# A change to a kernel

A Trainium2 kernel in Tile. Each change is traced through the code before it is run; then its result is given, and at the end why.

## The inputs

From the reference program:

~~~python
D_MODEL = 1024
BATCH = 1
SEQ = 1024
DEPTH = 1
HG_EXPAND = 128
HG_HEADS = D_MODEL // HG_EXPAND
HG_DK = HG_EXPAND
HG_DV = D_MODEL // HG_HEADS
HG_QK = HG_HEADS * HG_DK
HG_WIDTH = HG_HEADS * HG_DV
HG_CHUNK = 64
RET_HEADS = D_MODEL // 256
RET_DK = D_MODEL // RET_HEADS
RET_DV = 2 * RET_DK
RET_QK = RET_HEADS * RET_DK
RET_WIDTH = RET_HEADS * RET_DV
RET_CHUNK = 128
ROPE_BASE = 10000.0
D_FF = 4 * D_MODEL
DEEPNORM_ALPHA = (2 * DEPTH) ** 0.25
DEEPNORM_BETA = (8 * DEPTH) ** -0.25
LN_EPS = 1e-5
HEAD_NORM_EPS = 1e-6
ADA_SCALE = 0.1
IN_SIZES = (HG_QK, HG_QK, HG_WIDTH, HG_WIDTH,
            RET_QK, RET_QK, RET_WIDTH, RET_WIDTH,
            D_MODEL, D_MODEL)
IN_WIDTH = sum(IN_SIZES)
kernel_name = "hgrn2_retention_gated_hybrid_deepnorm_adaln"
_drawn_inputs = setup_inputs
def setup_inputs(seed: int = 0) -> dict:
    key = jax.random.key(seed)
    ks = jax.random.split(key, 20)
    f32 = jnp.float32
    def nrm(k, shape, scale):
        return jax.random.normal(k, shape, f32) * scale
    x = nrm(ks[0], (BATCH, SEQ, D_MODEL), 1.0)
    c = nrm(ks[1], (BATCH, D_MODEL), 1.0)
    positions = jnp.broadcast_to(jnp.arange(SEQ, dtype=jnp.int32), (BATCH, SEQ))
    lb_logits = nrm(ks[2], (DEPTH, HG_QK), 0.5)
    w_ada = nrm(ks[3], (DEPTH, D_MODEL, 6 * D_MODEL), ADA_SCALE * D_MODEL ** -0.5)
    b_ada = nrm(ks[4], (DEPTH, 6 * D_MODEL), 0.01)
    w_in = nrm(ks[5], (DEPTH, D_MODEL, IN_WIDTH), D_MODEL ** -0.5)
    w_pa = nrm(ks[6], (DEPTH, HG_WIDTH, D_MODEL), HG_WIDTH ** -0.5)
    w_pb = nrm(ks[7], (DEPTH, RET_WIDTH, D_MODEL), RET_WIDTH ** -0.5)
    w_o = nrm(ks[8], (DEPTH, D_MODEL, D_MODEL), DEEPNORM_BETA * D_MODEL ** -0.5)
    ln1_g = 1.0 + nrm(ks[9], (DEPTH, D_MODEL), 0.02)
    ln1_b = nrm(ks[10], (DEPTH, D_MODEL), 0.02)
    w_up = nrm(ks[11], (DEPTH, D_MODEL, D_FF), D_MODEL ** -0.5)
    b_up = nrm(ks[12], (DEPTH, D_FF), 0.02)
    w_down = nrm(ks[13], (DEPTH, D_FF, D_MODEL), DEEPNORM_BETA * D_FF ** -0.5)
    b_down = nrm(ks[14], (DEPTH, D_MODEL), 0.02)
    ln2_g = 1.0 + nrm(ks[15], (DEPTH, D_MODEL), 0.02)
    ln2_b = nrm(ks[16], (DEPTH, D_MODEL), 0.02)
    return {"x": x, "c": c, "positions": positions, "lb_logits": lb_logits,
            "w_ada": w_ada, "b_ada": b_ada, "w_in": w_in, "w_pa": w_pa, "w_pb": w_pb,
            "w_o": w_o, "ln1_g": ln1_g, "ln1_b": ln1_b, "w_up": w_up, "b_up": b_up,
            "w_down": w_down, "b_down": b_down, "ln2_g": ln2_g, "ln2_b": ln2_b}
def setup_inputs(seed=0):
    import zlib
    import numpy as np
    out = dict(_drawn_inputs(seed))
    spreads = {}
    factors = {'b_ada': 4.632,
     'ln1_g': 2.721,
     'ln1_b': 2.771,
     'b_up': 4.681,
     'b_down': 18.06,
     'ln2_g': 8.215,
     'ln2_b': 8.181}
    for name, (base, spread) in spreads.items():
        noise = np.random.default_rng([zlib.crc32(name.encode()), seed]).standard_normal(out[name].shape)
        drawn = base * np.exp(spread * noise) if base else spread * noise
        out[name] = __import__('jax').numpy.asarray(drawn.astype(out[name].dtype))
    for name, factor in factors.items():
        out[name] = (out[name] * factor).astype(out[name].dtype)
    return out
~~~

## The kernel

This version passes the check below. Parts that the changes do not touch are left out, as marked.

~~~python
import math
from contextlib import ExitStack
import numpy as np
import concourse.bass as bass
import concourse.tile as tile
from concourse import mybir
F32 = mybir.dt.float32
F32R = mybir.dt.float32r
I32 = mybir.dt.int32
U8 = mybir.dt.uint8
AF = mybir.ActivationFunctionType
ALU = mybir.AluOpType
PSUM = bass.MemoryType.PSUM
DRAM = bass.MemoryType.DRAM
P = 128
T = 1024
D = 1024
KT = D // P
HH = 8
RH = 4
DFF = 4 * D
FT = DFF // P
# ... lines 23 to 25 left out
C_HQ, C_HF, C_HI, C_HG = 0, 1024, 2048, 3072
C_RQ, C_RK, C_RV, C_RG = 4096, 5120, 6144, 8192
C_GA, C_GB = 10240, 11264
B_ADA, B_C, B_G1, B_B1, B_UP, B_LB = 0, 48, 56, 64, 72, 104
N_ROWS = 112
# ... lines 31 to 37 stand in the diff
N_MASK8 = P + 64 + 3 * 384
ADA_ORDER = [(s, g) for s in (S_GATE2, S_GATE1, S_SCALE2, S_SHIFT2) for g in range(4)]
H_DEFER = (3, 8)
H_ORDER = ((("hq", 0), ("hq", 1), ("hf", 0), ("hf", 1), ("hi", 0)), (("hi", 0), ("hq", 0), ("hf", 0), ("hq", 1), ("hf", 1)))
def constants():
# ... lines 43 to 50 left out
    lg = np.log1p(-np.exp2(np.float32(-5.0) - np.arange(RH, dtype=np.float32))).astype(np.float32)
# ... lines 52 to 60 left out
    for n, s in enumerate(H_SIZES):
        o = P + 64 + 192 * n
        half, quad = j // s % 4, j // (4 * s) == r // (2 * s)
        m[:, o:o + 64] = (half == r // s % 2 * 2) & quad
        m[:, o + 64:o + 128] = (half == 1) & quad
        m[:, o + 128:o + 192] = (half == 0) & quad
    return c, m
def weave(a, b, na, nb):
    da = db = False
    ia = ib = 0
    while not (da and db):
        if not da and (db or ia * nb <= ib * na):
            ia += 1
            da = next(a, a) is a
        elif not db:
            ib += 1
            db = next(b, b) is b
# ... lines 78 to 84 stand in the diff
    def tile(self, shape, dtype=F32, **kw):
        n, size = math.prod(shape[1:]), 1 if dtype == U8 else 4
        full = -(-n * size // LINE) * LINE // size
        if full == n:
            return self.pool.tile(list(shape), dtype, **kw)
        t = self.pool.tile([shape[0], full], dtype, **kw)[:, :n]
        return t if len(shape) == 2 else t.rearrange("p (a b) -> p a b", a=shape[1])
class Trunk:
    def __init__(self, ctx, tc, ins, out):
        self.ctx, self.tc, self.nc, self.i, self.out = ctx, tc, tc.nc, ins, out
# ... lines 95 to 97 left out
    def later(self, steps, fn):
        self.pend.append([steps, fn])
    def tick(self, flush=False):
        for p in self.pend:
            p[0] -= 1
        while self.pend and (flush or self.pend[0][0] <= 0):
            self.pend.pop(0)[1]()
    def uid(self, s):
        self.n += 1
        return f"{s}_{self.n}"
# ... lines 108 to 110 left out
    def ps(self, tag, shape=(P, 512)):
        bufs = {"d": 3, "a": 2, "b": 1, "c": 2}[tag]
        t = self.psum.tile([P, 512], F32, tag="ps_" + tag, bufs=bufs, name=self.uid("ps" + tag))
        return t[:shape[0], :shape[1]]
    def ut(self, dt=F32R, k=4):
        t = self.up.tile([P, 2048], dt, tag="U", bufs=N_LARGE, name=self.uid("U"))
        return t.rearrange("p (k t) -> p k t", k=k)
    def ublk(self, k, half):
        hi, lo = self.cb[("B11", "B12", "B21", "B22")[2 * (k // 4) + half]]
        return hi[:, k % 4], lo[:, k % 4]
    def split(self, hi, lo, src):
        self.nc.scalar.activation(hi, src, AF.Copy)
        self.nc.vector.tensor_tensor(lo, src, hi.bitcast(F32), op=ALU.subtract)
    def mm3(self, out, wh, wl, uh, ul, start, stop, more=False):
        mm = self.nc.tensor.matmul
        r = mm(out, wh, uh, start=start, stop=False, skip_group_check=more)
        mm(out, wh, ul, start=False, stop=False, skip_group_check=more)
        return r, mm(out, wl, uh, start=False, stop=stop, skip_group_check=more)
    def pieces(self, w, r0, c0):
        return [w[r0 + 512 * i:r0 + 512 * i + 512, c0:c0 + 256].rearrange("(k p) c -> p k c", p=P) for i in (0, 1)]
    def spec_T(self, w, r0, c0, key, place=("w", "w")):
        tiles = []
        for t in (0, 1):
            ops = []
            for i in (0, 1):
                src = (lambda a, t=t: a[:, :, t * P:(t + 1) * P])
# ... lines 137 to 142 left out
    def spec_1(self, ap, key, place="w"):
        return [ap], [(key, place, [((lambda d, a=ap: d if len(a.shape) == 2 else d.rearrange("p (k c) -> p k c", k=a.shape[1])), 0, (lambda a: a))])]
# ... lines 145 to 148 left out
    def specs_S(self, groups):
        V = self.nc.vector
        out, blocks = [], []
        for w, c0, key, inter in groups:
            blk = (lambda a, t, inter=inter: a[:, :, t::2] if inter else a[:, :, t * P:(t + 1) * P])
            st = {}
# ... lines 155 to 178 left out
    def build_stream(self, phases, early):
        self.w_tiles = []
        self.w_pcs = []
        for phase, specs in enumerate(phases):
            base = 0
            for pcs, tiles in specs:
                if pcs in ("next", "here"):
# ... lines 186 to 188 left out
                    continue
                base = len(self.w_pcs)
                self.w_pcs += pcs
                for key, place, ops in tiles:
                    self.w_tiles.append((early.get(key, phase), key, place, ops, list(range(base, base + len(pcs)))))
# ... lines 194 to 196 left out
        self.w_next = self.w_split = self.w_load = 0
    def _load_to(self, n):
        while self.w_load < min(n, len(self.w_pcs)):
            self._load(self.w_load)
            self.w_load += 1
# ... lines 202 to 208 stand in the diff
        while self.w_split < min(n, len(self.w_tiles)):
            phase, key, place, ops, ids = self.w_tiles[self.w_split]
            if phase > self.w_phase:
                return
            self._load_to(max(ids) + 3)
            raws = [self.w_raw[i] for i in ids]
            if place == "raw":
                self.w_done[self.w_split] = raws
                self.w_split += 1
                continue
            if place == "s":
                hi = self.sp.tile([P, 4, P], F32R, tag="bh", bufs=6, name=self.uid("bh"))
                lo = self.sp.tile([P, 4, P], F32R, tag="bl", bufs=6, name=self.uid("bl"))
# ... lines 222 to 225 left out
            if place == "U":
                t = self.ut(k=2)
                hi, lo = t[:, 0], t[:, 1]
            else:
                hi = self.wp.tile([P, 1024], F32R, tag="wh", bufs=3, name=self.uid("wh"))
                lo = self.wp.tile([P, 1024], F32R, tag="wl", bufs=3, name=self.uid("wl"))
# ... lines 232 to 235 left out
    def W(self, key, k=8, ahead=2):
        assert self.w_tiles[self.w_next][1] == key, (self.w_tiles[self.w_next][1], key)
        place = self.w_tiles[self.w_next][2]
        self._split_to(self.w_next + 1 + ahead)
        r = self.w_done.pop(self.w_next)
        self.w_next += 1
        if place in ("raw", "s"):
            return r
        hi, lo = r
        v = (lambda x: x.rearrange("p (k c) -> p k c", k=k))
        return v(hi), v(lo)
    def dense_T(self, wh, wl, half, rhs=None, tag="d"):
        rhs = rhs or self.ublk
        pd = self.ps(tag)
        for k in range(KT):
            uh, ul = rhs(k, half)
            self.mm3(pd, wh[:, k], wl[:, k], uh, ul, k == 0, k == KT - 1)
        return pd
    def combine(self, name, f):
        hi, lo = self.ut(), self.ut()
        self.cb[name] = (hi, lo)
        for j in (0, 2):
            self.split(hi[:, j:j + 2], lo[:, j:j + 2], f[:, j:j + 2])
            yield
    def combos(self, Bf, tp):
        V = self.nc.vector
        def sub(out, a, b):
            for j in (0, 2):
                V.tensor_tensor(out[:, j:j + 2], a[:, j:j + 2], b[:, j:j + 2], op=ALU.subtract)
        t1 = Bf["B11"]
        sub(t1, Bf["B12"], t1)
# ... lines 267 to 280 stand in the diff
        wh, wl = self.W(key + (name,), ahead=4)
        uh, ul = self.cb[cb]
        for k in range(4):
            self.mm3(pd, wh[:, k], wl[:, k], uh[:, k], ul[:, k], first and k == 0, k == 3, more=not first)
    def et(self):
        return self.ev.tile([P, 512], F32, tag="e", bufs=self.e_bufs, name=self.uid("e"))
    def keep(self, src):
        t = self.et()
        self.nc.scalar.activation(t, src, AF.Copy)
        return t
    def seven(self, groups):
        V = self.nc.vector
        Z = self.ps("c")
        self.product(Z, groups[0][0], "A12", "B21", True)
        for g, (key, use) in enumerate(groups):
# ... lines 296 to 299 left out
            X = self.ps("d")
# ... lines 301 to 303 left out
            Y = self.ps("a")
# ... lines 305 to 320 left out
    def consts(self):
# ... lines 322 to 327 left out
        rows = self.st.tile([P, P], F32, name="rows")
# ... lines 329 to 343 left out
        sg = self.small[:, 24:32]
        nc.scalar.activation(sg, c, AF.Sigmoid)
        self.cond = self.small[:, 32:40]
        nc.vector.tensor_tensor(self.cond, c, sg, op=ALU.mult)
        self.mod = cp.tile([P, 48], F32, name="mod")
        self.cols = cp.tile([P, P], F32, name="cols")
        self.rows = rows
# ... lines 351 to 364 left out
        self.lb = self.small[:, 56:64]
        nc.vector.tensor_tensor(self.lb, e, e, op=ALU.subtract)
# ... lines 367 to 381 left out
    def start(self):
        nc, i = self.nc, self.i
        st = self.st
# ... lines 385 to 387 left out
        Bf = {b: self.ut(F32) for b in blocks}
# ... lines 389 to 427 left out
        def turn(k, hf):
# ... lines 429 to 434 left out
            nc.scalar.activation(u, pt, AF.Identity,
                                 scale=self.mod[:, S_SCALE1 * 8 + k:S_SCALE1 * 8 + k + 1],
                                 bias=self.mod[:, S_SHIFT1 * 8 + k:S_SHIFT1 * 8 + k + 1])
# ... lines 438 to 443 left out
        wt = [self.W(("gb", 0, 0), ahead=0), self.W(("gb", 0, 1), ahead=0), self.W(("gb", 1, 0), ahead=0)]
        banks = [[self.ps("d"), self.ps("d")], [self.ps("d"), self.ps("a")], [self.ps("a"), self.ps("b")]]
# ... lines 446 to 462 left out
        for j, ((wh, wl), bk) in enumerate(zip(wt, banks)):
            for hf in (0, 1):
                self.mm3(bk[hf], wh[:, k], wl[:, k], *self.ublk(k, hf), False, True)
# ... lines 466 to 468 left out
        return banks, combos
    def start_end(self, banks, combos):
        nc = self.nc
        for m in range(4):
            if m == 3:
                wh, wl = self.W(("gb", 1, 1))
                banks.append([])
# ... lines 476 to 482 stand in the diff
    def use_gate(self, dst, silu):
        def use(m, half, src, bank):
            nc = self.nc
            t = self.et()
            nc.scalar.activation(t, src, AF.Sigmoid)
            if silu:
                nc.vector.tensor_tensor(t, t, src, op=ALU.mult)
            nc.gpsimd.dma_start(dst(m)[:, half * 512:half * 512 + 512], t)
        return use
    def use_turned(self, dst):
        kept = {}
        def use(m, half, src, bank):
            if m == 0:
                kept[half] = src
                return
            V = self.nc.vector
            sl = slice(half * 512, half * 512 + 512)
            pe, po = kept[half], src
            cos, sin = self.cos[:, sl], self.sin[:, sl]
            t = [self.et() for _ in range(3)]
            V.tensor_tensor(t[0], pe, cos, op=ALU.mult)
            V.tensor_tensor(t[1], pe, sin, op=ALU.mult)
            V.tensor_tensor(t[2], po, sin, op=ALU.mult)
            V.tensor_tensor(t[0], t[0], t[2], op=ALU.subtract)
            V.tensor_tensor(pe, po, cos, op=ALU.mult)
            V.tensor_tensor(t[1], t[1], pe, op=ALU.add)
            for e in (0, 1):
                self.nc.gpsimd.dma_start(dst[e * P:(e + 1) * P, sl], t[e])
# ... lines 511 to 522 left out
    def h_cols(self, p, what, hd):
# ... lines 524 to 526 left out
        wh, wl = self.W((what, p, hd))
# ... lines 528 to 532 left out
        for hf in (0, 1):
            sl = slice(hf * 512, hf * 512 + 512)
            pd = self.dense_T(wh, wl, hf)
# ... lines 536 to 541 left out
            else:
                sg = self.hp.tile([P, 512], F32, tag="sg", bufs=2, name=self.uid("sg"))
# ... lines 544 to 547 left out
    def h_values(self, p):
# ... lines 549 to 552 left out
        for t in range(8):
            pd = self.ps("d", (P, 256))
            for k in range(KT):
                wh, wl = w[k // 4]
# ... lines 557 to 562 left out
    def h_rec(self, p, hd):
# ... lines 564 to 568 left out
        V = nc.vector
# ... lines 570 to 583 left out
        X = self.hX
# ... lines 585 to 596 left out
            D2 = self.hp.tile([P, 2 * B], F32, tag=f"D{2 * ln + 1}", bufs=1, name=self.uid("D"))
            D4 = self.hp.tile([P, B], F32, tag=f"D{2 * ln + 2}", bufs=1, name=self.uid("D"))
# ... lines 599 to 627 left out
        for hf in (0, 1):
# ... lines 629 to 649 left out
                    ns = self.hp.tile([P, P], F32, tag="st", bufs=2, name=self.uid("st"))
# ... lines 651 to 661 left out
            rs = self.hp.tile([P, 4], F32, tag="rs", bufs=2, name=self.uid("rs"))
# ... lines 663 to 688 left out
                sg = self.hp.tile([P, 512], F32, tag="gate", bufs=2, name=self.uid("gate"))
# ... lines 690 to 692 left out
    def h_merge(self):
# ... lines 694 to 696 left out
            t = self.wr.tile([P, 1024], F32, tag="raw", bufs=4, name=self.uid("ohr"))
# ... lines 698 to 702 left out
        for m in range(KT):
            wh, wl = self.W(("pa", m // 2, m % 2))
            for hf in (0, 1):
                sl = slice(hf * 512, hf * 512 + 512)
                sg = self.rt("t", (P, 512), 4)
                nc.sync.dma_start(sg, self.ga_d[m][:, sl])
                pd = self.dense_T(wh, wl, hf, rhs)
# ... lines 710 to 712 left out
    def rotary(self):
        nc = self.nc
        V = nc.vector
        MAG = 12582912.0
        TWO_PI = 2.0 * math.pi
        def parts(v, bits):
# ... lines 719 to 732 left out
        W = 256
# ... lines 734 to 738 left out
        for s in range(T // W):
            cs = slice(s * W, (s + 1) * W)
# ... lines 741 to 761 left out
    def rt(self, tag, shape, bufs, dt=F32):
        return self.rp.tile(list(shape), dt, tag="r_" + tag, bufs=bufs, name=self.uid(tag))
    def r_qk(self, h):
        nc, V = self.nc, self.nc.vector
        st = self.rst[h] = {"q": [], "k": [], "kn": []}
        qh, ql = self.ut(), self.ut()
        nh, nl = self.ut(), self.ut()
        for hf in (0, 1):
            sl = slice(hf * 512, hf * 512 + 512)
            for what in ("rq", "rk"):
                res, t = [], []
                for e in (0, 1):
                    t.append(self.rt("t", (P, 512), 4))
                    nc.sync.dma_start(t[e], (self.rq_d if what == "rq" else self.rk_d)[h][e * P:(e + 1) * P, sl])
                    if what == "rq":
                        hi, lo = qh[:, 2 * hf + e], ql[:, 2 * hf + e]
                    else:
                        hi, lo = (self.rt(c, (P, 512), 2, F32R) for c in ("rkh", "rkl"))
# ... lines 780 to 796 left out
    def r_scores(self, h, hf):
        nc = self.nc
        st = self.rst[h]
# ... lines 800 to 802 left out
        for c in range(4):
            cs = slice(c * P, (c + 1) * P)
            for e in (0, 1):
                f, l = self.mm3(pa[:, cs], k[e][0][:, cs], k[e][1][:, cs], q[e][0][:, cs], q[e][1][:, cs], e == 0, e == 1)
                if e == 0 and prev is not None:
                    self.behind(f, prev)
            prev = l
        sf = self.rt("t", (P, 4, P), 4)
        nc.vector.tensor_tensor(sf, pa.rearrange("p (c i) -> p c i", c=4),
                                self.cst[:, K_CAUSAL:K_CAUSAL + P].unsqueeze(1).to_broadcast([P, 4, P]), op=ALU.mult)
        sh, sl = self.rt("sh", (P, 4, P), 2, F32R), self.rt("sl", (P, 4, P), 2, F32R)
        self.split(sh, sl, sf)
        st.setdefault("s", []).append((sh, sl))
# ... lines 816 to 822 stand in the diff
        for k in range(KT):
# ... lines 824 to 831 stand in the diff
        return hi, lo
# ... lines 833 to 839 stand in the diff
        of = [a[:, n] for a in (self.ut(F32), self.ut(F32)) for n in range(4)]
        for b in (0, 1):
            if b == 1:
                w = [self.W(("rv", h, b, 0), k=4), self.W(("rv", h, b, 1), k=4)]
            bs = slice(b * 256, b * 256 + 256)
            G = [self.ps("c", (P, 256)), self.ps("c", (P, 256))]
            gs = None
            v = early if b == 0 else [self.r_v(h, 0, w)]
            for n in range(8):
                if n < 7:
                    if n + 1 == len(v):
                        v.append(self.r_v(h, n + 1, w))
# ... lines 852 to 854 left out
                vh, vl = v[n]
                hf, c = n // 4, n % 4
                cs = slice(c * P, (c + 1) * P)
# ... lines 858 to 870 left out
                pairs = [(sh[:, c, :], vh), (sl[:, c, :], vh), (sh[:, c, :], vl)]
                if n > 0:
                    for e in (0, 1):
                        qh, ql = st["q"][hf][e]
                        gh, gl = gs[e]
                        pairs += [(qh[:, cs], gh), (ql[:, cs], gh), (qh[:, cs], gl)]
                for i, (l, r) in enumerate(pairs):
                    mm(po, l, r, start=i == 0, stop=i == len(pairs) - 1)
                gs = ns
                nc.scalar.activation(of[n][:, bs], po, AF.Copy, scale=self.cst[:, K_OSC + h * 8 + n:K_OSC + h * 8 + n + 1])
                if b == 1:
                    self.r_norm(h, n, of[n])
                self.tick()
# ... lines 884 to 894 stand in the diff
        self.later(4, lambda: self.r_out(h, n, of))
    def r_out(self, h, n, of):
        nc = self.nc
        pb = self.ps("a")
        for e in range(4):
            nc.tensor.transpose(pb[:, e * P:(e + 1) * P], of[:, e * P:(e + 1) * P], self.ident)
        ot = self.rt("ot", (P, 4, P), 2)
        nc.scalar.activation(ot, pb.rearrange("p (e t) -> p e t", e=4), AF.Copy)
        nc.gpsimd.dma_start(self.or_d[h].rearrange("(e p) t -> p e t", p=P)[:, :, n * P:(n + 1) * P], ot)
    def ada_group(self, sec, g):
        raws = self.W(("ada", sec, g))
        acc = self.rp.tile([P, 256], F32, tag="adacc", bufs=4, name=self.uid("acc"))
        for k in range(KT):
            self.ada_step(acc, raws[k // 4][:, k % 4, :], k, k == 0)
        if sec in (S_SHIFT2, S_SCALE2):
            self.later(3, lambda: self.ada_cols(acc, sec, 2 * g, 2, 1.0 if sec == S_SCALE2 else 0.0, self.ps("a", (P, 2))))
        else:
            self.later(3, lambda: self.ada_row(acc, sec, g))
    def ada_row(self, acc, sec, g):
        nc = self.nc
        pr = self.ps("a", (1, 256))
        nc.tensor.matmul(pr, self.ones, acc, start=True, stop=True)
        br = self.rp.tile([1, 256], F32, tag="brow", bufs=2, name=self.uid("brow"))
        nc.sync.dma_start(br, self.i["b_ada"][0:1, sec * D + 256 * g:sec * D + 256 * g + 256])
        nc.vector.scalar_tensor_tensor(br, pr, 1.0, br, op0=ALU.add, op1=ALU.add)
# ... lines 920 to 926 stand in the diff
        for hf in (0, 1):
            sl = slice(hf * 512, hf * 512 + 512)
            nc.vector.tensor_tensor(on[:, sl], on[:, sl], rg[:, sl], op=ALU.mult)
            self.split(o[:, 0, sl], o[:, 1, sl], on[:, sl])
        return o[:, 0], o[:, 1]
    def r_merge_acc(self, h, mp, os, halves, key, ahead):
        nc, V = self.nc, self.nc.vector
        wh, wl = self.W(key, k=4, ahead=ahead)
        for j in (0, 1):
            m = 2 * mp + j
            ms = slice(j * P, (j + 1) * P)
            for hf in halves:
                sl = slice(hf * 512, hf * 512 + 512)
# ... lines 940 to 944 left out
                pd = self.ps("d")
                for e in range(4):
                    self.mm3(pd, wh[:, e, ms], wl[:, e, ms], os[e][0][:, sl], os[e][1][:, sl], e == 0, e == 3)
                ya = self.y[hf](m // 4)[:, m % 4]
                if h == 0:
                    nc.scalar.activation(ya, pd, AF.Copy)
                else:
                    V.tensor_tensor(ya, ya, pd, op=ALU.add)
                if h == RH - 1:
                    V.tensor_tensor(ya, ya, gb, op=ALU.mult)
                    nc.gpsimd.tensor_tensor(ya, ya, y1, op=ALU.add)
    def row(self, pool, ap, tag):
# ... lines 957 to 967 stand in the diff
    def out_proj(self):
        nc, V, i = self.nc, self.nc.vector, self.i
        op = self.op
        s2, h2 = self.mod[:, S_SCALE2 * 8:S_SCALE2 * 8 + 8], self.mod[:, S_SHIFT2 * 8:S_SHIFT2 * 8 + 8]
        g1 = self.row(op, self.g_d[S_GATE1], "g1")
        xts = []
        def x_rows(t):
            xts.append(op.tile([P, D], F32, tag="xt", bufs=2, name=self.uid("xt")))
            nc.sync.dma_start(xts[t], i["x"][t * P:(t + 1) * P, :])
# ... lines 977 to 984 stand in the diff
            RA = self.row(op, i["ln1_g"], "RA")
            RB = self.row(op, i["ln1_b"], "RB")
            V.tensor_scalar(RA, RA, ALPHA, None, op0=ALU.mult)
            for j in range(2):
                js = slice(j * 512, j * 512 + 512)
                tt = op.tile([P, D], F32, tag="zp", bufs=1, name=self.uid("rb"))
                t0, t1 = tt[:, :512], tt[:, 512:]
                nc.sync.dma_start(t0, self.g_d[S_GATE2][:, js].to_broadcast([P, 512]))
                nc.sync.dma_start(t1, i["b_down"][:, js].to_broadcast([P, 512]))
                V.tensor_tensor(t0, t0, t1, op=ALU.mult)
                V.scalar_tensor_tensor(RB[:, js], RB[:, js], ALPHA, t0, op0=ALU.mult, op1=ALU.add)
            return A, B, RA, RB
        def y_parts(t):
            yh = self.wp.tile([P, 8, P], F32R, tag="wh", bufs=3, name=self.uid("yh"))
            yl = self.wp.tile([P, 8, P], F32R, tag="wl", bufs=3, name=self.uid("yl"))
            for q in (0, 1):
                ks = slice(4 * q, 4 * q + 4)
                self.split(yh[:, ks], yl[:, ks], self.y[t // 4](q)[:, :, t % 4 * P:t % 4 * P + P])
            return yh, yl
        ys = y_parts(0)
        for t in range(8):
            yh, yl = ys
            if t < 7:
# ... lines 1008 to 1014 stand in the diff
                for k in range(KT):
# ... lines 1016 to 1024 stand in the diff
                x_rows(t + 2)
            self.tick()
            if t == 0:
                cf = coefs()
            self.later(1, lambda t=t, z=z: self.out_second(t, z, *cf))
            if t == 6:
                self._split_to(self.w_next + 1)
        self.tick(True)
        drain(self.u2)
    def out_second(self, t, z, A, B, RA, RB):
        nc, V = self.nc, self.nc.vector
        hf, tl = t // 4, t % 4
        ts = slice(tl * P, (tl + 1) * P)
# ... lines 1038 to 1040 left out
        for q in (0, 1):
# ... lines 1042 to 1044 left out
            for k in range(4):
                kk = 4 * q + k
                nc.scalar.activation(self.u2f[f"B{q + 1}{hf + 1}"][:, k, ts], pt[:, k * P:(k + 1) * P], AF.Identity,
                                     scale=A[:, kk:kk + 1], bias=B[:, kk:kk + 1])
        zp = self.op.tile([P, D], F32, tag="zp", bufs=1, name=self.uid("zp"))
        V.tensor_tensor(zp, z, RA, op=ALU.mult)
        V.tensor_tensor(zp, zp, RB, op=ALU.add)
        nc.gpsimd.dma_start(self.z2_d[t], zp)
        if t == 3:
            self.u2 = self.second_parts(0)
        elif t > 3:
            next(self.u2, None)
    def second_parts(self, hf):
# ... lines 1058 to 1150 stand in the diff
    k.up = k.pool("u", "left")
    k.cp = k.pool("const", "left")
    k.wr = k.pool("raw", "left")
    k.psum = k.pool("psum", space=PSUM)
    k.dp = k.pool("dram", space=DRAM)
    dt = lambda name, n, rows=P: [k.dp.tile([rows, T], F32, name=f"{name}{j}") for j in range(n)]
    k.oh_d, k.hg_d = dt("oh_d", HH), dt("hg_d", HH)
# ... lines 1158 to 1164 stand in the diff
    w_in = ins["w_in"]
    kept = []
    for p in range(4):
        kept.append((("hg", p), C_HG + 256 * p, k.use_gate(lambda m, p=p: k.hg_d[2 * p + m], True)))
    light = []
    for h in range(RH):
        for j in (0, 1):
            light.append((("rg", h, j), C_RG + 512 * h + 256 * j,
# ... lines 1173 to 1182 left out
    first = [k.spec_T(w_in, 0, C_GB + 256 * m, ("gb", m)) for m in (0, 1)]
# ... lines 1184 to 1191 left out
    for h in range(RH):
        for b in (0, 1):
            plain.append(k.spec_N(w_in, 0, C_RV + 512 * h + 256 * b, ("rv", h, b)))
            for s, g in ADA_ORDER[4 * h + 2 * b:4 * h + 2 * b + 2]:
                c0 = s * D + 256 * g
                pcs = [ins["w_ada"][512 * i:512 * i + 512, c0:c0 + 256].rearrange("(k p) c -> p k c", p=P) for i in (0, 1)]
                plain.append((pcs, [(("ada", s, g), "raw", None)]))
    for m in range(4):
        plain.append(k.spec_T(ins["w_pa"], 0, 256 * m, ("pa", m)))
    for h in range(RH):
        for hv in (0, 1) if h == RH - 1 else (0,):
            for mp in range(4):
                w = ins["w_pb"][512 * h:512 * h + 512, 256 * mp:256 * mp + 256].rearrange("(k p) c -> p k c", p=P)
                plain.append(k.spec_1(w, ("pb", h, mp, hv)))
                if h == RH - 1:
# ... lines 1207 to 1217 stand in the diff
        with ExitStack() as sx:
            k.wp = k.pool("w0", "left", sx)
            with ExitStack() as s:
                k.st = k.pool("start", "right", s)
                begun = k.start()
            k.sp = k.pool("s", "right", sb)
            k.w_phase = 1
            k.start_end(*begun)
        with ExitStack() as se:
            k.ev = k.pool("ev", "left", se)
            k.rp = k.pool("rot", "left", se)
            k.e_bufs = 12
            k.cos = k.rp.tile([P, T], F32, name="cos")
# ... lines 1231 to 1234 left out
    k.wp = k.pool("w", "left", sw)
    k.w_phase = 2
    with ExitStack() as s:
        k.hp = k.pool("h", "right", s)
        drain(k.reload())
        X = k.ut(F32)
# ... lines 1241 to 1244 left out
        k.hq = [k.up.tile([P, 2048], F32, tag="U", bufs=N_LARGE, name=f"hq{j}")[:, :1536].rearrange("p (w b) -> p w b", w=3)
                for j in (0, 1)]
# ... lines 1247 to 1256 left out
        for _ in k.h_merge():
            k.tick()
    k.wo = []
    with ExitStack() as sy:
# ... lines 1261 to 1275 left out
        with ExitStack() as s:
            k.op = k.pool("op", "right", s)
            k.out_proj()
    with ExitStack() as sh:
        k.w_phase = 3
        k.sp = k.pool("s2", "right", sh)
        with ExitStack() as s:
            k.tp = k.pool("tf", "right", s)
            drain(k.second_parts(1))
            k.up_plain()
            drain(k.combos(k.u2f, k.tp))
        sw.close()
# ... lines 1288 to 1297 stand in the diff
    import concourse.bacc as bacc
    from concourse.bass_utils import run_bass_kernel_spmd
    nc = bacc.Bacc("TRN2", target_bir_lowering=False, num_devices=1)
    arrays, aps = {}, {}
    def put(name, a):
        a = np.ascontiguousarray(a)
        arrays[f"in_{name}"] = a
        aps[name] = nc.dram_tensor(f"in_{name}", a.shape, mybir.dt.from_np(a.dtype), kind="ExternalInput").ap()
    for name in _INS:
        a = np.asarray(inputs[name])
        if name == "x" or name.startswith("w_"):
            a = a.reshape(a.shape[1:])
# ... lines 1310 to 1319 left out
~~~

## The check

Each version is built for the chip and then run in the instruction-level simulator with its race detector on. The run must end, and the outputs must be finite and agree with the reference within bounds. A version can fail by a data race, a semaphore race, a deadlock, NaN or inf, wrong values, a read of memory that it has not written, or a refusal by the build. The simulator fills memory that was never written with NaN and refuses most reads of bytes that still belong to an earlier tile. Tile gives a tile its slot at its first write; tiles of one tag take their slots in the order in which the code first writes them, while other ready work may be reordered; a deadlock over slots is found when the kernel is built.

## Change 1, to the kernel above

~~~diff
--- before.py
+++ after.py
@@ -31,7 +31,7 @@
 S_SHIFT1, S_SCALE1, S_GATE1, S_SHIFT2, S_SCALE2, S_GATE2 = range(6)
 K_ID, K_CAUSAL, K_THETA, K_VSC, K_OSC = 0, 128, 256, 257, 289
 N_CONST = 321
-TAIL = 7
+DOWN_TAIL = 6
 N_LARGE = 14
 H_SIZES = (2, 8, 32)
 N_MASK = P + 64 + 3 * 192
@@ -78,7 +78,7 @@
 def drain(g):
     for _ in g:
         pass
-LINE = 128
+LINE = 256
 class Pool:
     def __init__(self, pool):
         self.pool = pool
@@ -202,7 +202,7 @@
     def _load(self, i):
         ap = self.w_pcs[i]
         t = self.wr.tile([P, 1024], F32, tag="raw", bufs=4, name=self.uid("raw"))
-        v = t if len(ap.shape) == 2 else t.rearrange("p (k c) -> p k c", k=ap.shape[1])
+        v = t[:, :ap.shape[1]] if len(ap.shape) == 2 else t.rearrange("p (k c) -> p k c", k=ap.shape[1])
         self.nc.sync.dma_start(v, ap)
         self.w_raw[i] = v
     def _split_to(self, n):
@@ -267,14 +267,14 @@
         yield
         yield from self.combine("T1", t1)
         yield "T1"
-        t2 = tp.tile([P, 4, 512], F32, tag="tf", bufs=2, name=self.uid("tf"))
-        sub(t2, Bf["B22"], t1)
         t3 = Bf["B12"]
         sub(t3, Bf["B22"], t3)
-        yield from self.combine("T2", t2)
-        t4 = tp.tile([P, 4, 512], F32, tag="tf", bufs=2, name=self.uid("tf"))
+        t2 = Bf["B22"]
+        sub(t2, t2, t1)
+        t4 = tp.tile([P, 4, 512], F32, tag="tf", bufs=1, name=self.uid("tf"))
         sub(t4, Bf["B21"], t2)
         yield
+        yield from self.combine("T2", t2)
         yield from self.combine("T3", t3)
         yield from self.combine("T4", t4)
     def product(self, pd, key, name, cb, first):
@@ -476,7 +476,7 @@
             for hf in (0, 1):
                 if m == 3:
                     banks[3].append(self.dense_T(wh, wl, hf))
-                sg = self.wp.tile([P, 512], F32, tag="gate", bufs=1, name=self.uid("gate"))
+                sg = self.wp.tile([P, 512], F32, tag="gate", bufs=2, name=self.uid("gate"))
                 nc.scalar.activation(sg, banks[m][hf], AF.Sigmoid)
                 nc.gpsimd.dma_start(self.gb_d[m][:, hf * 512:hf * 512 + 512], sg)
         drain(combos)
@@ -816,7 +816,7 @@
     def behind(self, a, b):
         self.tc.add_manual_dep(a.ins, b.ins.name, mybir.DependencyInfo(mybir.DependencyClass.NoSync, mybir.DependencyReason.DATA),
                                reason="accumulation groups of one bank in turn")
-    def r_v(self, h, t, w):
+    def r_v(self, h, t, w, to=None):
         nc = self.nc
         pd = self.ps("d", (P, 256))
         tk = slice(t % 4 * P, (t % 4 + 1) * P)
@@ -824,8 +824,7 @@
             wh, wl = w[k // 4]
             uh, ul = self.ublk(k, t // 4)
             self.mm3(pd, uh[:, tk], ul[:, tk], wh[:, k % 4], wl[:, k % 4], k == 0, k == KT - 1)
-        hi = self.rt("vh", (P, 256), 3, F32R)
-        lo = self.rt("vl", (P, 256), 3, F32R)
+        hi, lo = to or (self.rt("vh", (P, 256), 3, F32R), self.rt("vl", (P, 256), 3, F32R))
         sc = self.cst[:, K_VSC + h * 8 + t:K_VSC + h * 8 + t + 1]
         nc.scalar.activation(hi, pd, AF.Copy, scale=sc)
         nc.vector.scalar_tensor_tensor(lo, pd, sc, hi.bitcast(F32), op0=ALU.mult, op1=ALU.subtract)
@@ -833,7 +832,11 @@
     def r_head(self, h):
         nc, V = self.nc, self.nc.vector
         w = [self.W(("rv", h, 0, 0), k=4), self.W(("rv", h, 0, 1), k=4)]
-        early = [self.r_v(h, 0, w), self.r_v(h, 1, w)]
+        if h == 0:
+            t = self.ut(k=8)
+            early = [self.r_v(h, n, w, (t[:, 2 * n], t[:, 2 * n + 1])) for n in range(4)]
+        else:
+            early = [self.r_v(h, n, w) for n in (0, 1)]
         yield from self.r_qk(h)
         st = self.rst[h]
         mm = nc.tensor.matmul
@@ -884,11 +887,10 @@
                 yield
     def r_norm(self, h, n, of):
         nc, V = self.nc, self.nc.vector
-        b6 = self.rt("b6", (P, 6), 2)
-        mv = self.rt("mv", (P, 2), 2)
+        stat = self.rt("stat", (P, 16), 2)
+        b6, mv, rs = stat[:, 0:6], stat[:, 8:10], stat[:, 12:13]
         V.bn_stats(b6, of)
         V.bn_aggr(mv, b6)
-        rs = self.rt("rs", (P, 1), 2)
         V.tensor_scalar(rs, mv[:, 1:2], HEAD_EPS, None, op0=ALU.add)
         nc.gpsimd.tensor_tensor(rs, rs, self.mhalf[:, :1], op=ALU.pow)
         V.tensor_scalar(of, of, mv[:, 0:1], rs, op0=ALU.subtract, op1=ALU.mult)
@@ -920,7 +922,7 @@
         nc.gpsimd.dma_start(self.g_d[sec][0:1, 256 * g:256 * g + 256], br)
     def r_merge_gate(self, h, e):
         nc = self.nc
-        on, rg = (self.mp.tile([P, T], F32, tag=c, bufs=2, name=self.uid(c)) for c in ("onr", "rgr"))
+        on, rg = (self.wr.tile([P, T], F32, tag="raw", bufs=4, name=self.uid(c)) for c in ("onr", "rgr"))
         nc.sync.dma_start(on, self.or_d[h][e * P:(e + 1) * P, :])
         nc.sync.dma_start(rg, self.rg_d[h][e * P:(e + 1) * P, :])
         o = self.ut(k=2)
@@ -957,11 +959,10 @@
         t = pool.tile([P, D], F32, tag=tag, bufs=1, name=self.uid(tag))
         self.nc.sync.dma_start(t, ap.to_broadcast([P, D]))
         return t
-    def norm_stats(self, pool, b6):
+    def norm_stats(self, stat):
         nc, V = self.nc, self.nc.vector
-        mv = pool.tile([P, 2], F32, tag="mv", bufs=2, name=self.uid("mv"))
-        rs = pool.tile([P, 1], F32, tag="rs", bufs=2, name=self.uid("rs"))
-        V.bn_aggr(mv, b6)
+        mv, rs = stat[:, 16:18], stat[:, 20:21]
+        V.bn_aggr(mv, stat[:, 0:12].rearrange("p (c s) -> p c s", c=2))
         V.tensor_scalar(rs, mv[:, 1:2], LN_EPS, None, op0=ALU.add)
         nc.gpsimd.tensor_tensor(rs, rs, self.mhalf[:, :1], op=ALU.pow)
         return mv, rs
@@ -977,8 +978,8 @@
         x_rows(0)
         x_rows(1)
         def coefs():
-            A = op.tile([P, 8], F32, name="u2A")
-            B = op.tile([P, 8], F32, name="u2B")
+            AB = op.tile([P, 16], F32, name="u2AB")
+            A, B = AB[:, 0:8], AB[:, 8:16]
             V.tensor_tensor(A, self.cols[:, B_G1:B_G1 + 8], s2, op=ALU.mult)
             V.tensor_tensor(B, self.cols[:, B_B1:B_B1 + 8], s2, op=ALU.mult)
             V.tensor_tensor(B, B, h2, op=ALU.add)
@@ -1008,7 +1009,7 @@
                 ys = y_parts(t + 1)
             xt = xts[t]
             z = op.tile([P, D], F32, tag="z", bufs=2, name=self.uid("z"))
-            b6 = op.tile([P, 2, 6], F32, tag="b6", bufs=2, name=self.uid("b6"))
+            stat = op.tile([P, 32], F32, tag="stat", bufs=2, name=self.uid("stat"))
             for ch in (0, 1):
                 cs = slice(ch * 512, ch * 512 + 512)
                 po = self.ps("d")
@@ -1016,9 +1017,9 @@
                     self.mm3(po, yh[:, k], yl[:, k], self.wo[k][0][:, 0, cs], self.wo[k][1][:, 0, cs], k == 0, k == KT - 1)
                 V.tensor_tensor(z[:, cs], po, g1[:, cs], op=ALU.mult)
                 V.scalar_tensor_tensor(z[:, cs], xt[:, cs], ALPHA, z[:, cs], op0=ALU.mult, op1=ALU.add)
-                V.bn_stats(b6[:, ch, :], z[:, cs])
-            mv, rs = self.norm_stats(op, b6)
-            nm = op.tile([P, 1], F32, tag="nm", bufs=2, name=self.uid("nm"))
+                V.bn_stats(stat[:, 6 * ch:6 * ch + 6], z[:, cs])
+            mv, rs = self.norm_stats(stat)
+            nm = stat[:, 24:25]
             V.scalar_tensor_tensor(nm, mv[:, 0:1], -1.0, rs, op0=ALU.mult, op1=ALU.mult)
             nc.scalar.activation(z, z, AF.Identity, scale=rs, bias=nm)
             if t < 6:
@@ -1058,93 +1059,166 @@
         for q in (0, 1):
             b = f"B{q + 1}{hf + 1}"
             yield from self.combine(b, self.u2f[b])
-    def use_square(self, j):
+    def keep_h(self, j, name, t):
+        self.nc.gpsimd.dma_start(self.h_d[j][name], t)
+    def use_square(self, j, tile, last):
+        V = self.nc.vector
+        h = {}
         def use(m, half, src, bank):
             nc = self.nc
             i = 2 * j + m
-            t = self.et()
+            t = tile() if bank else src
             nc.scalar.activation(t, src, AF.Relu, bias=self.cols[:, B_UP + i:B_UP + i + 1])
             nc.scalar.activation(t, t, AF.Square)
-            nc.gpsimd.dma_start(self.h_d[i][:, half * 512:half * 512 + 512], t)
+            h[(half, m)] = t
+            name = f"L{half + 1}{m + 1}"
+            if name != "L21":
+                self.keep_h(j, name, t)
+            if name == "L21":
+                h["S3"] = tile()
+                V.tensor_tensor(h["S3"], h[(0, 0)], t, op=ALU.subtract)
+                self.keep_h(j, "S3", h["S3"])
+            elif name == "L22":
+                s1, s2 = h[(1, 0)], tile()
+                V.tensor_tensor(s1, s1, t, op=ALU.add)
+                self.keep_h(j, "S1", s1)
+                V.tensor_tensor(s2, s1, h[(0, 0)], op=ALU.subtract)
+                self.keep_h(j, "S2", s2)
+                h["S2"] = s2
+            if (m, half) == last:
+                s4 = tile()
+                V.tensor_tensor(s4, h[(0, 1)], h["S2"], op=ALU.subtract)
+                self.keep_h(j, "S4", s4)
         return use
     def up_plain(self):
-        nc = self.nc
         wt = [self.W(("up", 0, t)) for t in (0, 1)]
+        tile = lambda: self.tp.tile([P, 512], F32, tag="relu", bufs=4, name=self.uid("relu"))
+        use = self.use_square(0, tile, (1, 1))
         for half in (0, 1):
             for m in (0, 1):
-                pd = self.dense_T(*wt[m], half)
-                t = self.wp.tile([P, 512], F32, tag="relu", bufs=1, name=self.uid("relu"))
-                nc.scalar.activation(t, pd, AF.Relu, bias=self.cols[:, B_UP + m:B_UP + m + 1])
-                nc.scalar.activation(t, t, AF.Square)
-                nc.gpsimd.dma_start(self.h_d[m][:, half * 512:half * 512 + 512], t)
-    def h_load(self, hf, m):
-        t = self.hp.tile([P, 512], F32, tag="hr", bufs=3, name=self.uid("hr"))
-        self.nc.sync.dma_start(t, self.h_d[m][:, hf * 512:hf * 512 + 512])
-        return t
-    def down_all(self):
+                use(m, half, self.dense_T(*wt[m], half), True)
+    def down_seven(self):
         nc, V, i = self.nc, self.nc.vector, self.i
         fp = self.fp
-        h = {0: self.h_load(0, 0), 1: self.h_load(0, 1)}
-        for hf in (0, 1):
-            banks = [[self.ps("d"), self.ps("d")], [self.ps("d"), self.ps("a")],
-                     [self.ps("a"), self.ps("b")], [self.ps("c"), self.ps("c")]]
-            lead = FT if hf == 0 else FT - TAIL
-            if hf == 1:
-                hend = [self.ut() for _ in range(4)]
-            last = []
-            for m in range(FT):
-                near = hf == 1 and m >= lead - 3
-                wh, wl = self.W(("dn", hf, m), k=1, ahead=min(m - lead + 8, 6) if near else 2)
-                n = hf * FT + m
-                if n + 2 < 2 * FT:
-                    h[n + 2] = self.h_load((n + 2) // FT, (n + 2) % FT)
-                if m < lead:
-                    hh = self.hp.tile([P, 512], F32R, tag="hh", bufs=3, name=self.uid("hh"))
-                    hl = self.hp.tile([P, 512], F32R, tag="hl", bufs=3, name=self.uid("hl"))
-                else:
-                    hh, hl = (hend[(m - lead) // 2][:, 2 * ((m - lead) % 2) + e] for e in (0, 1))
-                self.split(hh, hl, h.pop(n))
-                if n == 2:
-                    g2 = self.row(fp, self.g_d[S_GATE2], "g2")
-                    lg = self.row(fp, i["ln2_g"], "l2g")
-                    lb = self.row(fp, i["ln2_b"], "l2b")
-                self.tick()
-                if m >= lead:
-                    last.append((m, hh, hl, wh, wl))
-                    continue
-                for t in range(4):
-                    for ch in (0, 1):
-                        self.down(banks, t, ch, hh, hl, wh, wl, m)
-            for t in range(4):
-                z = fp.tile([P, D], F32, tag="z", bufs=4, name=self.uid("z"))
-                for ch in (0, 1):
-                    for m, hh, hl, wh, wl in last:
-                        self.down(banks, t, ch, hh, hl, wh, wl, m)
-                    cs = slice(ch * 512, ch * 512 + 512)
-                    V.tensor_tensor(z[:, cs], banks[t][ch], g2[:, cs], op=ALU.mult)
-                fin = lambda t=4 * hf + t, z=z: self.final_norm(t, z, lg, lb)
-                if hf == 0:
-                    self.later(3 + 4 * t, fin)
-                else:
-                    fin()
-    def final_norm(self, t, z, lg, lb):
-        nc, V, fp = self.nc, self.nc.vector, self.fp
-        zp = fp.tile([P, D], F32, tag="zp", bufs=1, name=self.uid("zp"))
-        nc.sync.dma_start(zp, self.z2_d[t])
-        b6 = fp.tile([P, 2, 6], F32, tag="b6", bufs=2, name=self.uid("b6"))
-        halves = [slice(ch * 512, ch * 512 + 512) for ch in (0, 1)]
-        for ch, cs in enumerate(halves):
-            V.tensor_tensor(z[:, cs], z[:, cs], zp[:, cs], op=ALU.add)
-            V.bn_stats(b6[:, ch, :], z[:, cs])
-        mv, rs = self.norm_stats(fp, b6)
-        for cs in halves:
-            V.scalar_tensor_tensor(z[:, cs], z[:, cs], mv[:, 0:1], lg[:, cs], op0=ALU.subtract, op1=ALU.mult)
-            V.scalar_tensor_tensor(z[:, cs], z[:, cs], rs, lb[:, cs], op0=ALU.mult, op1=ALU.add)
-            nc.sync.dma_start(self.out[t * P:(t + 1) * P, cs], z[:, cs])
-    def down(self, banks, t, ch, hh, hl, wh, wl, m):
-        ts = slice(t * P, (t + 1) * P)
-        cs = slice(ch * 512, ch * 512 + 512)
-        self.mm3(banks[t][ch], hh[:, ts], hl[:, ts], wh[:, 0, cs], wl[:, 0, cs], m == 0, m == FT - 1)
+        banks = {"Y": [self.ps(c) for c in "aacc"], "X": [self.ps(c) for c in "dddb"]}
+        J = FT // 2
+        stages = ((("L12", "R21", "Y", True), ("L11", "R11", "X", True)),
+                  (("S1", "T1", "Y", True), ("S2", "T2", "X", False)),
+                  (("S4", "R22", "Y", False), ("S3", "T3", "X", False)),
+                  (("L22", "T4", "X", False),))
+        seq = [(s, j, p) for s, st in enumerate(stages) for j in range(J) for p in range(len(st))]
+        t2 = [self.ut(F32) for _ in range(J // 4)]
+        T2 = [t2[j // 4][:, j % 4] for j in range(J)]
+        loaded, parts, raws = {}, {}, {}
+        def load(n):
+            s, j, p = seq[n]
+            t = loaded[n] = self.hp.tile([P, 512], F32, tag="hr", bufs=4, name=self.uid("hr"))
+            nc.sync.dma_start(t, self.h_d[j][stages[s][p][0]])
+        def prepare(n):
+            s, j, p = seq[n]
+            left, right = stages[s][p][:2]
+            if n + 3 < len(seq) and n + 3 not in loaded:
+                load(n + 3)
+            if p == 0 and s < 3:
+                raws[j] = self.W(("dn", s, j))
+            r = raws.get(j)
+            tmp = lambda: self.hp.tile([P, 512], F32, tag="tf", bufs=2, name=self.uid("tf"))
+            if right == "R21":
+                src = r[0][:, 1]
+            elif right == "R11":
+                src = r[0][:, 0]
+            elif right == "T1":
+                src = self.t1 = tmp()
+                V.tensor_tensor(src, r[0][:, 512:], r[0][:, :512], op=ALU.subtract)
+            elif right == "T2":
+                src = T2[j]
+                V.tensor_tensor(src, r[1], self.t1, op=ALU.subtract)
+            elif right == "R22":
+                src = r[0][:, 1]
+            elif right == "T3":
+                src = tmp()
+                V.tensor_tensor(src, r[0][:, 1], r[0][:, 0], op=ALU.subtract)
+                V.tensor_tensor(T2[j], r[1], T2[j], op=ALU.subtract)
+            else:
+                src = T2[j]
+            u = self.ut()
+            self.split(u[:, 0], u[:, 1], loaded.pop(n))
+            self.split(u[:, 2], u[:, 3], src)
+            parts[n] = u
+        def multiply(n, tts, last):
+            s, j, p = seq[n]
+            bank, first = stages[s][p][2:]
+            u = parts[n]
+            for tt in tts:
+                ts = slice(tt * P, tt * P + P)
+                self.mm3(banks[bank][tt], u[:, 0, ts], u[:, 1, ts], u[:, 2], u[:, 3], first and j == 0, j == J - 1,
+                         more=not first)
+        rows = [fp.tile([P, D], F32, name=f"row{t}") for t in range(8)]
+        stats = fp.tile([P, 8, 32], F32, name="stats")
+        lo, up = slice(0, 512), slice(512, 1024)
+        consts = {}
+        def first_part(t, cs, bank=None):
+            z = rows[t][:, cs]
+            V.tensor_tensor(z, z if bank is None else bank, consts["g2"][:, cs], op=ALU.mult)
+            zp = fp.tile([P, 512], F32, tag="zp", bufs=3, name=self.uid("zp"))
+            nc.sync.dma_start(zp, self.z2_d[t][:, cs])
+            V.tensor_tensor(z, z, zp, op=ALU.add)
+            V.bn_stats(stats[:, t, 6 * (cs.start // 512):6 * (cs.start // 512) + 6], z)
+        def second_part(t):
+            mv, rs = self.norm_stats(stats[:, t])
+            for cs in (lo, up):
+                z = rows[t][:, cs]
+                V.scalar_tensor_tensor(z, z, mv[:, 0:1], consts["lg"][:, cs], op0=ALU.subtract, op1=ALU.mult)
+                V.scalar_tensor_tensor(z, z, rs, consts["lb"][:, cs], op0=ALU.mult, op1=ALU.add)
+                nc.sync.dma_start(self.out[t * P:(t + 1) * P, cs], z)
+        def keep(bank, t, cs):
+            nc.scalar.activation(rows[t][:, cs], bank, AF.Copy)
+        def add(bank, t, cs):
+            V.tensor_tensor(rows[t][:, cs], rows[t][:, cs], bank, op=ALU.add)
+        AHEAD = 5
+        for n in range(3):
+            load(n)
+        for n in range(AHEAD):
+            prepare(n)
+        later = []
+        for n, (s, j, p) in enumerate(seq):
+            if n + AHEAD < len(seq):
+                prepare(n + AHEAD)
+            if n == 4:
+                for name, ap in (("g2", self.g_d[S_GATE2]), ("lg", i["ln2_g"]), ("lb", i["ln2_b"])):
+                    consts[name] = self.row(fp, ap, name)
+            if later:
+                later.pop(0)()
+            if s == 3 and j >= J - DOWN_TAIL:
+                if j == J - 1:
+                    for tt in range(4):
+                        for m in range(n - DOWN_TAIL + 1, n + 1):
+                            multiply(m, (tt,), True)
+                        first_part(4 + tt, lo, banks["X"][tt])
+                        second_part(4 + tt)
+                continue
+            multiply(n, range(4), j == J - 1)
+            if j < J - 1:
+                continue
+            for tt in range(4):
+                X, Y = banks["X"][tt], banks["Y"][tt]
+                if (s, p) == (0, 0):
+                    keep(Y, tt, lo)
+                elif (s, p) == (0, 1):
+                    add(X, tt, lo)
+                    later.append(lambda tt=tt: first_part(tt, lo))
+                elif (s, p) == (1, 0):
+                    keep(Y, 4 + tt, up)
+                elif (s, p) == (1, 1):
+                    keep(X, tt, up)
+                elif (s, p) == (2, 0):
+                    add(Y, tt, up)
+                    later.append(lambda tt=tt: first_part(tt, up))
+                elif (s, p) == (2, 1):
+                    add(X, 4 + tt, up)
+                    later.append(lambda tt=tt: first_part(4 + tt, up))
+            if (s, p) == (2, 1):
+                later += [lambda tt=tt: second_part(tt) for tt in range(4)]
 def build(ctx, tc, ins, out):
     k = Trunk(ctx, tc, ins, out)
     k.pool("edge", "right").pool.tile([P, 24], F32, name="edge")
@@ -1158,7 +1232,8 @@
     k.or_d, k.rg_d = dt("or_d", RH, 512), dt("rg_d", RH, 512)
     k.rq_d, k.rk_d = dt("rq_d", RH, 256), dt("rk_d", RH, 256)
     k.ga_d, k.gb_d, k.y1_d = dt("ga_d", KT), dt("gb_d", KT), dt("y1_d", KT)
-    k.h_d = dt("h_d", FT)
+    k.h_d = [{c: k.dp.tile([P, 512], F32, name=f"h_d{j}{c}") for c in ("L11", "L12", "L22", "S1", "S2", "S3", "S4")}
+             for j in range(FT // 2)]
     k.b12_d = k.dp.tile([P, 2048], F32, name="b12_d")
     k.z2_d = [k.dp.tile([P, D], F32, name=f"z2_d{t}") for t in range(8)]
     k.g_d = {s: k.dp.tile([1, D], F32, name=f"g_d{s}") for s in (S_GATE1, S_GATE2)}
@@ -1207,11 +1282,17 @@
                     kk = 4 * hv + mp
                     plain.append(k.spec_1(ins["w_o"][kk * P:(kk + 1) * P, :], ("wo", kk), "U"))
     plain.append(k.spec_T(ins["w_up"], 0, 0, ("up", 0)))
-    ups = [(("up", j), k.use_square(j)) for j in range(1, 16)]
+    ups = [(("up", j), k.use_square(j, k.et, (1, 0))) for j in range(1, 16)]
     rest = k.specs_S([(ins["w_up"], 256 * key[1], key, False) for key, _ in ups])
-    for hf in (0, 1):
-        for m in range(FT):
-            rest.append(k.spec_1(ins["w_down"][m * P:(m + 1) * P, :], ("dn", hf, m), "U"))
+    wd = ins["w_down"]
+    two = lambda j, cs: wd[256 * j:256 * j + 256, cs].rearrange("(k p) c -> p k c", p=P)
+    lo, up = slice(0, 512), slice(512, 1024)
+    for st in range(3):
+        for j in range(FT // 2):
+            pcs = {0: [two(j, lo)],
+                   1: [wd[256 * j:256 * j + P, :], wd[256 * j + P:256 * j + 256, up]],
+                   2: [two(j, up), wd[256 * j + P:256 * j + 256, lo]]}[st]
+            rest.append((pcs, [(("dn", st, j), "raw", None)]))
     sevens = k.specs_S([(w_in, c0, key, key[0] in ("rq", "rk")) for key, c0, _ in kept])
     k.build_stream([first, sevens, plain, rest], {("hq", 0, 0): 1})
     with ExitStack() as sb:
@@ -1288,10 +1369,10 @@
         k.hp = k.pool("hparts", "left")
         with ExitStack() as se:
             k.ev = k.pool("ev2", "left", se)
-            k.e_bufs = 11
+            k.e_bufs = 14
             drain(k.seven(ups))
     k.fp = k.pool("ffn", "left")
-    k.down_all()
+    k.down_seven()
 _INS = ["x", "c", "positions", "lb_logits", "w_ada", "b_ada", "w_in", "w_pa", "w_pb", "w_o", "ln1_g", "ln1_b",
         "w_up", "b_up", "w_down", "b_down", "ln2_g", "ln2_b"]
 def kernel(**inputs):
~~~

### Trace

1. The hunks, in order.
 - `TAIL` becomes `DOWN_TAIL = 6`; `LINE` goes from 128 to 256 bytes of padding.
 - `_load` narrows a 2D destination to the width of its source (tag "raw").
 - `combos` puts t2 in `Bf["B22"]`, and "tf" drops to 1 buffer.
 - The start "gate" tag gets 2 buffers.
 - `r_v` takes `to`; head 0 makes 4 early values in one U tile.
 - `r_norm` and `norm_stats` use slices of one `stat` tile; `u2A`/`u2B` become one tile.
 - `r_merge_gate` uses the "raw" tag.
 - `use_square` and `up_plain` also store sums S1..S4.
 - `down_seven` replaces `down_all`; `h_d` and the `dn` stream change; `e_bufs` is 14.

2. Algebra of `down_seven`. Stage 0 gives Y = L12·R21 and X = L11·R11; `keep(Y, tt, lo)` and `add(X, tt, lo)` make C11. Stage 1 restarts Y = S1·T1 and extends X by S2·T2. Y goes to rows 4..7 up and X to rows 0..3 up. Stage 2 adds S4·R22 to Y, so `add(Y, tt, up)` gives L11R11+S2T2+S1T1+S4R22, which is C12. It adds S3·T3 to X, so rows 4+tt up get C22. Stage 3 adds L22·T4. With `V.tensor_tensor(T2[j], r[1], T2[j], op=ALU.subtract)`, T4 = R21−T2, so the plus sign gives C21.

3. Which bytes are R11..R22? Stage 0 loads `two(j, lo)`: index 0 is R11 and 1 is R21. Stage 1 loads the first 128 rows whole (R11|R12) and R22 in 512 columns, so T1 = R12−R11 and T2 = R22−T1. Stage 2 loads `two(j, up)` and R21, so T3 = R22−R12. The 512-wide pieces fit because of `t[:, :ap.shape[1]]`; the 3D pieces rearrange 1024 as 2×512. The pairing of `wd[256 * j...]` with feature tiles 2j and 2j+1 matches `i = 2 * j + m`.

4. Left side. The stages read L11, L12, L22, S1, S2, S3, S4, exactly the names in `k.h_d`. L21 is not stored, and S1 overwrites it after S3 has read it. S3 = L11−L21, S1 = L21+L22, S2 = S1−L11, S4 = L12−S2: the four needed sums. In `up_plain` the calls come (half,m) = 00, 01, 10, 11 with `last` (1,1), so S2 exists before S4. For `seven`, the order of the `use` calls is left out. `last` = (m 1, half 0) fits the Winograd order C11, C12, C22, C21. Writing into `src` when `bank` is false is safe if `seven` has finished with it, and those lines are left out too.

5. Does "relu" with 4 buffers lock up? L11, L12, L21, S3 take four. L22 is the fifth while L11 still waits for S2, which itself needs L22. S3 is free after its DMA, and slots come from a free pool, so L22 takes that one. S2 takes L22's slot once S1 is formed and L22 stored; S4 takes L11's or S1's. No cycle.

6. PSUM in `down_seven`. Y takes a, a, c, c and X takes d, d, d, b: 8 banks against 3+2+1+2. X is read after `stop` at j = 15 and then continues with start false and `more` true. The Trainium skill (PSUM) says the written-bits stay set until the next first_mm on that bank and that a synchronised read of a partial sum is allowed. Each output covers its whole bank, so no neighbouring group is cleared. Y restarts in stage 1 only after `keep(Y, 4 + tt, up)`'s predecessor, the stage 0 `keep(Y, tt, lo)`, in tracked order.

7. Trips. `seq` has 32·3+16 = 112 entries. `prepare` runs 5 ahead, so six `u` tiles live, plus four T2 tiles: 10 of 14 U slots. At stage 3, j = 10..14 multiply nothing; at j = 15, `range(n - DOWN_TAIL + 1, n + 1)` is j = 10..15, and `stop` comes on j = 15. Those six `u` tiles need no seventh. `self.t1` is set at p = 0 and used at p = 1 of the same j.

8. Is a deferred call lost or early? `consts` is filled at n = 4 and first used after n = 31. After (2,0) four calls wait; one is popped at (2,1), then 4+4 are added, making 11. Stage 3 pops one per trip, before the `continue`, so all are gone by j = 10. `first_part(tt, lo)` and `(tt, up)` precede `second_part(tt)`; for rows 4..7 the up part came earlier and the lo part directly before. Stats 0:12 are both written before `bn_aggr`.

9. Raw slots. The last `up` calls use `ahead=4`, so dn pieces 0..5 are issued for 4 slots before any reader is traced. Pieces 4 and 5 wait for readers of 0 and 1, which need only U slots and "hr" loads. The hr loads are other ready work and may go first. Stage 1, with two pieces a tile, issues more, still in tag order, each released by splits that need no later raw.

10. `r_merge_gate` in "raw": `_load_to(max(ids) + 3)` leaves at most two unread pieces, since the current ones are split at once. `on` and `rg` fill the other two and are released by their own multiply and split. The `ada` raws precede `pa` in the stream, so they are consumed. The call site is left out.

11. `combos`. T3 is taken from B22 before B22 is overwritten; T2 = B22−T1; T4 = B21−T2, as before. U slots: 4 Bf + 8 parts + 2 for T1 = 14. T2's parts need two: B11 is free after T2 and B21 after T4, and both subtractions now precede `combine("T2", t2)`. B22 then frees one for T3, as B21 did before. Closed for the `u2f` call, where `second_parts(1)` has split B22 first; the start call's splits are left out.

12. Head 0's extra U tile: 8 parts + q and kn (4) + t + the first `of` tile = 14. The second `of` tile is first written at n = 4, when the matmuls of n = 0..3 have read t. At n = 3, `n + 1 == len(v)` starts value 4. `t[:, 2 * n + 1]` reaches 7 of 8, each 256 wide.

13. Space. ev2 plus hparts was 11·2048+9·2048 = 40960 and is now 14·2048+6·2048 = 40960. `tp` was 16384 and is 8192+4·2048 = 16384. Final stage: U 114688, raw 16384, hp 12288, fp 32768+1024+12288+6144 = 52224, total 195584 bytes. That is against about 212,800 usable, leaving about 17,200 for the constants, likely a few KiB. Padding to 256 adds little elsewhere.

14. Small tiles. Slices 0:12, 16:18, 20:21, 24:25 fit in 32; 0:6, 8:10, 12:13 fit in 16. GpSimd touches only SBUF there. With a bank, `first_part` has one PSUM input and one SBUF input on the Vector engine.

15. Weighing. No certain fault emerges. The riskiest access is X continuing over stages after being read, closed by `more=not first` with `start` false. Next is the 15-tile U demand in head 0, closed by the late first write of the second `of` tile. What remains rests on left-out lines of `seven` and `start`. The forecast is a pass.

Verdict before the run: it passes the check (chance of passing: 80 in 100).

### Result

The version passed the check. It also gave the right result on a Trainium2 chip.

## Why change 1 passed

A near version read memory that it had not written, or went out of bounds:

~~~text
RuntimeError: Attempt to read data for sbuf tensor stats_19061 (id: 2605) accessed memory that's potentially conflicting with
  - bh_3352_18884 (line 89, 
~~~

From that version to this one:

~~~diff
--- before.py
+++ after.py
@@ -1188,4 +1188,6 @@
                 for name, ap in (("g2", self.g_d[S_GATE2]), ("lg", i["ln2_g"]), ("lb", i["ln2_b"])):
                     consts[name] = self.row(fp, ap, name)
+            if later:
+                later.pop(0)()
             if s == 3 and j >= J - DOWN_TAIL:
                 if j == J - 1:
@@ -1197,6 +1199,4 @@
                 continue
             multiply(n, range(4), j == J - 1)
-            if n % 2 and later:
-                later.pop(0)()
             if j < J - 1:
                 continue
~~~

The easiest place to break is the `later` queue in `down_seven`. At n = 94 it receives four `first_part(tt, up)` calls. One is popped at n = 95, and eight are then appended, which makes 11. With the pop ahead of the `continue`, the trips n = 96 to 106 run all 11, so every `first_part(4 + tt, up)` has filled its `stats[:, t, 6:12]` before `second_part(4 + tt)` reads 0:12 at n = 111.

The near version popped under `if n % 2 and later`, after the `continue`. It also entered stage 3 with 11 calls, but popped only at n = 97, 99, 101, 103 and 105. Those five are three remaining `first_part(tt, up)` calls and the ones for rows 4 and 5. `first_part(6, up)`, `first_part(7, up)` and four `second_part` calls never ran. `norm_stats(stats[:, 6])` would then read six words that nothing wrote, in bytes that an earlier `bh` tile had held. The message names `stats` and `bh`; row 6 is the likely reader, since the cut message gives no row. The deciding rule comes from the code (a deferred call must be traced before its reader) and the message (such bytes may not be read).

The trace in hindsight. The forecast was right. Step 8 decided it: its count of 11 calls, all gone by j = 10, recounts correctly, the last going at n = 106. One detail of step 9 is false: in stage 1 the raw pieces are released by the subtractions that form T1 and T2, not by splits. Its conclusion stands, since those subtractions need no later raw piece. Step 15 ranks the X bank and the U demand as riskiest and leaves out this queue. Step 11 names only one slot for T3, whose `combine` takes two; the other is not accounted for. Steps 4, 10 and 11 rest partly on left-out lines of `seven`, the call site and `start`. Step 13's constants of "a few KiB" are a guess. The pass settles, for the simulator and for the one chip run, the doubts about slots, space and X continuing after a read.

To carry over. When a change drains deferred calls inside a loop that has a `continue`, count the pushes and the pops up to the first trip that reads their results, and see on which side of the `continue` the pop stands.
